# A change to a kernel

A Trainium2 kernel in Tile. Each change is traced through the code before it is run; then its result is given, and at the end why.

## The inputs

From the reference program:

~~~python
D_MODEL = 1024
BATCH = 1
SEQ = 512
DEPTH = 1
MEM_LEN = 256
ML_HEADS = 4
ML_DQK = 64
ML_DV = 128
ML_CONV = 4
ML_CHUNK = 64
ML_W = ML_HEADS * ML_DV
ML_QK_W = 2 * ML_HEADS * ML_DQK
RW_HEADS = 8
RW_DH = 64
RW_W = RW_HEADS * RW_DH
RW_DECAY_LORA = 64
RW_AAA_LORA = 64
RW_GATE_LORA = 128
RW_IN_W = 3 * RW_W + RW_DECAY_LORA + RW_AAA_LORA + RW_GATE_LORA
RW_SIZES = (RW_W, RW_W, RW_W, RW_DECAY_LORA, RW_AAA_LORA, RW_GATE_LORA)
RW_GN_EPS = 64e-5
CA_HEADS = 4
CA_DH = 128
CA_W = CA_HEADS * CA_DH
N_BRANCH = 3
IN_SIZES = (ML_QK_W, ML_W, ML_W, ML_HEADS, ML_HEADS, RW_IN_W, CA_W, N_BRANCH * D_MODEL)
D_IN = sum(IN_SIZES)
N_EXPERTS = 32
TOP_K = 4
D_FF = 1024
SWIGLU_LIMIT = 7.0
SWIGLU_ALPHA = 1.702
MOE_BLOCK = 128
DN_ALPHA = (2 * DEPTH) ** 0.25
DN_BETA = (8 * DEPTH) ** -0.25
LN_EPS = 1e-5
kernel_name = 'hybrid_mlstm_rwkv7_xattn_moe_deepnorm'
~~~

The reference program's inputs, by name, type and shape:

~~~text
x: float32 [1, 512, 1024]
mem: float32 [1, 256, 1024]
ln_in_g: float32 [1024]
ln_in_b: float32 [1024]
mem_ln_g: float32 [1024]
mem_ln_b: float32 [1024]
w_in: float32 [1, 1024, 6920]
ml_conv_w: float32 [1, 4, 512]
ml_conv_b: float32 [1, 512]
ml_ig_b: float32 [1, 4]
ml_fg_b: float32 [1, 4]
ml_norm_g: float32 [1, 512]
rw_mu: float32 [1, 1792]
rw_w0: float32 [1, 512]
rw_w_up: float32 [1, 64, 512]
rw_a0: float32 [1, 512]
rw_a_up: float32 [1, 64, 512]
rw_g_up: float32 [1, 128, 512]
rw_kk: float32 [1, 512]
rw_ka: float32 [1, 512]
rw_rk: float32 [1, 8, 64]
rw_ln_g: float32 [1, 512]
rw_ln_b: float32 [1, 512]
ca_w_kv: float32 [1, 1024, 1024]
gate_b: float32 [1, 3072]
w_br_ml: float32 [1, 512, 1024]
w_br_rw: float32 [1, 512, 1024]
w_br_ca: float32 [1, 512, 1024]
w_o: float32 [1, 1024, 1024]
ln1_g: float32 [1, 1024]
ln1_b: float32 [1, 1024]
router_w: float32 [1, 1024, 32]
router_b: float32 [1, 32]
w_gu: float32 [1, 32, 1024, 2048]
b_gu: float32 [1, 32, 2048]
w_dn: float32 [1, 32, 1024, 1024]
b_dn: float32 [1, 32, 1024]
ln2_g: float32 [1, 1024]
ln2_b: float32 [1, 1024]
~~~

## The kernel

This version passes the check below. Parts that the changes do not touch are left out, as marked.

~~~python
from contextlib import ExitStack
import numpy as np
import concourse.bass as bass
import concourse.bacc as bacc
import concourse.tile as tile
from concourse import mybir
from concourse._compat import with_exitstack
from concourse.bass_utils import run_bass_kernel_spmd
from concourse.masks import make_identity
F32 = mybir.dt.float32
F32R = mybir.dt.float32r
I32 = mybir.dt.int32
# ... lines 13 to 18 left out
DS = bass.ds
D = 1024
S = 512
M = 256
NE = 32
DFF = 1024
P = 128
# ... lines 26 to 41 left out
MANUAL = dict(engines={mybir.EngineType.PE})
# ... lines 43 to 46 left out
def kernel_fn(ctx, tc, A, out, dbg=None, upto=99):
    nc = tc.nc
    V, G, SC, PE = nc.vector, nc.gpsimd, nc.scalar, nc.tensor
# ... lines 50 to 53 left out
    wr = wrs.enter_context(tc.tile_pool(name="wr", bufs=1, side="right"))
# ... lines 55 to 63 left out
    def act(o, i, f, bias=0.0, scale=1.0, **kw):
        return SC.activation(o, i, f, bias=bias, scale=scale, **kw)
    def split(H, L, src):
        act(H, src, AF.Copy)
        V.tensor_tensor(L, src, H.bitcast(F32), op=OP.subtract)
    def mm3(ps, l, r, start, stop):
        PE.matmul(ps, l[1], r[0], start=start, stop=False)
        PE.matmul(ps, l[0], r[0], start=False, stop=False)
        PE.matmul(ps, l[0], r[1], start=False, stop=stop)
# ... lines 73 to 85 left out
    min_ = [ld.tile([P, D], F32, name="min", tag="xin", bufs=6) for _ in range(2)]
    xin = [ld.tile([P, D], F32, name="xin", tag="xin", bufs=6) for _ in range(4)]
# ... lines 88 to 91 left out
    G.memset(ones, 1.0)
    mhalf = const.tile([P, 16], F32, name="mhalf")
    G.memset(mhalf, -0.5)
    ident = const.tile([P, P], F32, name="ident")
    make_identity(nc, ident)
    def rsq(o, var, eps, n):
        G.tensor_scalar(o, var, eps, None, op0=OP.add)
        G.tensor_tensor(o, o, mhalf[:, 0:n], op=OP.pow)
# ... lines 100 to 109 left out
        V.tensor_scalar(dst, src, s[0], s[1], op0=OP.subtract, op1=OP.mult)
# ... lines 111 to 114 left out
    G.iota(idx_pm, pattern=[[1, P]], base=0, channel_multiplier=-1, allow_small_or_imprecise_dtypes=True)
    pcol = const.tile([P, 1], F32, name="pcol")
    G.iota(pcol, pattern=[[0, 1]], base=0, channel_multiplier=1, allow_small_or_imprecise_dtypes=True)
    frow = const.tile([P, P], F32, name="frow")
    G.iota(frow, pattern=[[1, P]], base=0, channel_multiplier=0, allow_small_or_imprecise_dtypes=True)
    def pv(name, i=0, n=1):
        return par[:, POFF[name] + i:POFF[name] + i + n]
    class Order:
# ... lines 123 to 125 left out
        def spawn(self, *gens):
            for g in gens:
                self.live.append([g, self.now])
# ... lines 129 to 134 left out
        def prep(self, i):
            while self.prepped <= i and self.prepped < len(self.units):
# ... lines 137 to 164 left out
                if self.due(x[1]):
                    try:
                        w = next(x[0])
                        x[1] = self.now + w if isinstance(w, (int, float)) else w
                    except StopIteration:
                        self.live.remove(x)
                    return True
            return False
        def run(self, until=None, drain=False):
            while (self.live if not (until or drain) else
                   drain and (self.live or self.pos < len(self.units)) or until and until not in self.done):
                if self.step() or self.stream():
                    continue
                t = [x[1] for x in self.live if isinstance(x[1], (int, float))]
                t += [self.done[x[1]] + 1.0 for x in self.live if isinstance(x[1], str) and x[1] in self.done]
                assert t, ("stuck", [x[1] for x in self.live], self.pos)
                self.now = max(self.now, min(t))
    S_ = Order()
    def bcast(t, ap):
        n = ap.shape[-1]
        nc.gpsimd.dma_start(t, bass.AP(tensor=ap.tensor, offset=ap.offset, ap=[[0, P], [1, n]]))
        return t
    spawn, run, done = S_.spawn, S_.run, S_.done
    def mm(o, l, r, start=True, stop=True):
        S_.cost(o, l, r)
        PE.matmul(o, l, r, start=start, stop=stop)
    def tr(o, i, idn):
        S_.cost(o, i, idn)
        PE.transpose(o, i, idn)
    def m3(ps, l, r, start, stop):
        mm(ps, l[1], r[0], start, False)
        mm(ps, l[0], r[0], False, False)
        mm(ps, l[0], r[1], False, stop)
    yes = lambda: True
    def unit(name, src, c0, x, evac, n=S, ready=yes, K=D):
        kt = K // P
        w = 1024 // kt
        def load():
            raw = wr.tile([P, kt, w], F32, name="wraw", tag="wraw", bufs=WB)
            nc.sync.dma_start(raw, src[:, c0:c0 + w].rearrange("(k p) c -> p k c", p=P))
            return raw
        def prep():
            raw = early.pop(name, None)
            raw = load() if raw is None else raw
            H = wr.tile([P, kt, w], F32R, name="wH", tag="wH", bufs=2)
            L = wr.tile([P, kt, w], F32R, name="wL", tag="wL", bufs=2)
            split(H, L, raw)
            return H, L
        def go(u):
            H, L = u["w"]
            xx = x()
            for q in range(0, w, P):
                ps = mmps()
                for k in range(kt):
                    m3(ps[:, 0:n], (H[:, k, q:q + P], L[:, k, q:q + P]),
                       (xx[0][:, k, :], xx[1][:, k, :]), k == 0, k == kt - 1)
                    if k % 2 and k < kt - 1:
                        yield 1
                g = evac(ps[:, 0:n], q // P)
                if g is not None:
                    spawn(g)
                if q + P < w:
                    yield 1
        S_.units.append(dict(name=name, prep=prep, run=go, ready=ready, load=load))
# ... lines 229 to 235 stand in the diff
    qk_d, v_d, og_d = keep("qk_d", (4, S)), keep("v_d", (4, 4, P)), keep("og_d", (4, S))
    gt_d, hc_d = keep("gt_d", (8, S)), keep("hc_d", (4, S))
    mr_d, bs_d = (dram.tile([n, S], F32, name=f"rows{n}") for n in (4, 8))
    def spt(name="spt"):
        return sp.tile([P, S], F32, name=name, tag="sp", bufs=5)
    def spill(dst, t):
        nc.gpsimd.dma_start(dst, t)
    xnT = (xnp.tile([P, 8, S], F32R, name="xnH"), xnp.tile([P, 8, S], F32R, name="xnL"))
    mnT = (mnp.tile([P, 8, M], F32R, name="mnH"), mnp.tile([P, 8, M], F32R, name="mnL"))
    xa_d = dram.tile([S, D], F32, name="xa_d")
    def ln_T(tiles, dst, g, b, k):
        n = len(tiles) * P
        tp = tps()
        for i, t in enumerate(tiles):
            tr(tp[:, i * P:(i + 1) * P], t[:, k * P:(k + 1) * P], ident)
        f = ld.tile([P, 512], F32, name="xf", tag="xf", bufs=3)
        act(f[:, 0:n], tp[:, 0:n], AF.Identity, bias=pv(b, k), scale=pv(g, k))
        act(dst[0][:, k, :], f[:, 0:n], AF.Copy)
        V.tensor_tensor(dst[1][:, k, :], f[:, 0:n], dst[0][:, k, :].bitcast(F32), op=OP.subtract)
    ommu = const.tile([P, 14], F32, name="ommu")
    omka = const.tile([P, 4], F32, name="omka")
    hsel = sp.tile([P, 4, 8], F32, name="hsel")
    before = const.tile([P, P], F32, name="before")
    cum = sp.tile([P, P], F32, name="cum")
    scmask = sp.tile([P, P], F32, name="scmask")
    id64 = sp.tile([P, 64], F32, name="id64")
    def consts_a():
        tp = tps()
        tr(tp[:, 0:32], pin[0], ident[0:32, 0:32])
        act(par[:, 0:32], tp[:, 0:32], AF.Copy)
    def consts_b():
        tp = tps()
        tr(tp[:, 0:NPAR - 32], pin[1], ident[0:NPAR - 32, 0:NPAR - 32])
        act(par[:, 32:NPAR], tp[:, 0:NPAR - 32], AF.Copy)
        V.tensor_scalar(ommu, pv("rw_mu", 0, 14), -1.0, 1.0, op0=OP.mult, op1=OP.add)
        V.tensor_scalar(omka, pv("rw_ka", 0, 4), -1.0, 1.0, op0=OP.mult, op1=OP.add)
        V.tensor_scalar(before, idx_pm, 0.0, None, op0=OP.is_gt)
        V.tensor_scalar(cum, idx_pm, 0.0, None, op0=OP.is_ge)
        pmod = const.tile([P, 1], F32, name="pmod")
        V.tensor_scalar(pmod, pcol, 64.0, -64.0, op0=OP.is_ge, op1=OP.mult)
        V.tensor_tensor(pmod, pmod, pcol, op=OP.add)
        V.tensor_scalar(scmask[:, 0:64], frow[:, 0:64], pmod, None, op0=OP.is_gt)
        V.tensor_scalar(scmask[:, 64:128], frow[:, 0:64], pmod, None, op0=OP.is_ge)
        V.tensor_scalar(id64, frow[:, 0:64], pmod, None, op0=OP.is_equal)
        pdiv = const.tile([P, 1], F32, name="pdiv")
        V.tensor_scalar(pdiv, pcol, 64.0, None, op0=OP.is_ge)
        for j in range(4):
            V.tensor_scalar(hsel[:, j, :], frow[:, 0:8], -2.0 * j, pdiv, op0=OP.add, op1=OP.is_equal)
    flags = {}
    def ln_x():
        yield LX[0]
        s = []
        for i, t in enumerate(xin):
            mu, rs = ln_stats(t, ld)
            nm = ld.tile([P, 1], F32, name="nm", tag="nm", bufs=4)
            G.tensor_scalar(nm, mu, rs, -1.0, op0=OP.mult, op1=OP.mult)
            s.append((t, rs, nm))
            yield LX[1]
            if i:
                t, rs, nm = s[i - 1]
                act(t, t, AF.Identity, bias=nm, scale=rs)
                yield LX[2]
        t, rs, nm = s[3]
        act(t, t, AF.Identity, bias=nm, scale=rs)
        yield LX[3]
        for k in range(8):
            ln_T(xin, xnT, "ln_in_g", "ln_in_b", k)
            if k == 0:
                gB, bB = (bcast(ld.tile([P, D], F32, name=n, tag="xin", bufs=6), a)
# ... lines 305 to 308 left out
        for i in (2, 0, 3, 1):
            e = V if i < 2 else G
# ... lines 311 to 316 left out
    def ev_km(j):
        def ev(ps, _):
            t = spt()
            act(t[:, 0:M], ps, AF.Copy)
            spill(km_d[:, j, :], t[:, 0:M])
        return ev
    def ev_vm(j):
        def ev(ps, _):
            t = spt()
            act(t[:, 0:M], ps, AF.Copy)
            def post():
# ... lines 328 to 332 left out
                act(u[:, 0:M], tp[:, 0:M], AF.Copy)
# ... lines 334 to 349 left out
    for k in range(8):
# ... lines 351 to 353 left out
        if k == 3:
            S_.prep(1)
            params(nc.sync, [n for n, _ in PARAMS if n not in first])
    spawn(ln_x())
    run()
    run(until="vm3")
# ... lines 360 to 376 left out
    G.memset(fgb, 0.0)
# ... lines 378 to 380 left out
    G.memset(ZT, 0.0)
# ... lines 382 to 387 left out
    def tmp(n, bufs=2):
# ... lines 389 to 391 left out
    for i in range(2):
        G.memset(shs[i][:, 0:1], 0.0)
        G.memset(ws[i][:, :, 0:1], 0.0)
    def shift(dst, ps, j):
        sh = shs[j % 2]
        act(sh[:, 1:], ps, AF.Copy, scale=pv("rw_mu", j))
        V.scalar_tensor_tensor(dst, ps, ommu[:, j:j + 1], sh[:, 0:S], op0=OP.mult, op1=OP.add)
    def ev_wdad(ps, _):
        shift(wdad, ps, 12)
        act(wdad[0:64, :], wdad[0:64, :], AF.Tanh)
    def ev_gd(ps, _):
# ... lines 403 to 408 left out
    G.memset(oneh, 0.0)
    G.memset(oneh[:, :, 0:1], 1.0)
    ops_ = {}
    def ev_rk(n, j):
        def ev(ps, _):
# ... lines 414 to 417 left out
    def ev_vr(j):
        return lambda ps, _: shift(vF[:, j, :], ps, 8 + j)
# ... lines 420 to 426 left out
    def front(j):
# ... lines 428 to 430 left out
        act(sq, k, AF.Square, scale=pv("rw_kk", j))
        ps = tps()
        mm(ps, lr[64:128, j * P:(j + 1) * P], wdad[64:128, :])
        act(a, ps, AF.Sigmoid, bias=pv("rw_a0", j))
        ps = tps()
# ... lines 436 to 443 left out
        act(w[:, :, 1:65], w[:, :, 1:65], AF.Exp, scale=-EH)
        act(rin, rin, AF.Ln)
        act(rin, rin, AF.Exp, scale=-0.5)
# ... lines 447 to 460 left out
        V.tensor_tensor(kn, kn, a, op=OP.mult)
# ... lines 462 to 465 left out
        V.tensor_tensor(k, k, a, op=OP.mult)
# ... lines 467 to 471 left out
        for pb in range(2):
# ... lines 473 to 478 left out
            act(AT[:, :, 2 * j + pb, :], tp[:, 0:256].rearrange("p (i t) -> p i t", i=4), AF.Copy)
# ... lines 480 to 482 left out
        if j == 0:
            act(bs, bps[0:8, :], AF.Copy)
# ... lines 485 to 489 left out
    def ev_plain(dst, j, f, **kw):
        def ev(ps, _):
# ... lines 492 to 495 left out
    def ev_conv(j):
        def ev(ps, _):
            xp = sp.tile([P, S + 3], F32, name="xp", tag="xp")
            G.memset(xp[:, 0:3], 0.0)
            act(xp[:, 3:], ps, AF.Copy)
# ... lines 501 to 509 left out
    def ev_v(h):
        def ev(ps, _):
            t = spt()
            act(t, ps, AF.Copy)
            def post():
# ... lines 515 to 519 left out
                act(u, tp, AF.Copy)
# ... lines 521 to 525 left out
    def gate_prep():
        wg = wr.tile([P, 8, P], F32, name="wg", tag="wraw", bufs=WB)[:, :, 0:8]
# ... lines 528 to 532 left out
        for a, b in ((0, 0), (32, 4)):
            split(wgH[:, :, a:a + 4], wgL[:, :, a:a + 4], wg[:, :, b:b + 4])
# ... lines 535 to 537 left out
        ps = mmps()
# ... lines 539 to 545 left out
    def ml_gates(gr):
# ... lines 547 to 551 left out
        act(tg.rearrange("p a b -> p (a b)"), tp[:, 0:144], AF.Copy)
# ... lines 553 to 557 left out
        act(y, ab, AF.Exp, scale=-1.0)
        V.tensor_scalar(den, y, 2.0, None, op0=OP.add)
        V.reciprocal(den, den)
        V.tensor_tensor(z, y, den, op=OP.mult)
        V.tensor_tensor(z2, z, z, op=OP.mult)
# ... lines 563 to 567 left out
        V.tensor_tensor(sr, sr, z, op=OP.mult)
        V.scalar_tensor_tensor(lf, f, 0.0, sr, op0=OP.min, op1=OP.subtract)
# ... lines 570 to 577 left out
        V.tensor_tensor(at_, ig, Bt, op=OP.subtract)
# ... lines 579 to 588 left out
        act(em, em, AF.Exp, scale=-1.0)
# ... lines 590 to 592 left out
    for j in range(4):
        unit(f"cq{j}", w_in, C_CA + j * P, X_, ev_plain(qc_d, j, AF.Copy))
    S_.units.append(dict(name="ifg", prep=gate_prep, run=gate_run, ready=yes))
# ... lines 596 to 602 left out
    def gate_units(b, js):
        def ev(j):
            def f(ps, _):
# ... lines 606 to 612 left out
        for j in js:
            unit(f"gt{b}{j}", w_in, C_GATE + b * D + j * P, X_, ev(j), ready=yes if b == 2 else has("lt"))
    def branch(b, w, q):
        def ev(ps, jj):
            j = 2 * q + jj
            g = gts.pop((b, j), None)
# ... lines 619 to 633 left out
    def heads():
# ... lines 635 to 638 left out
        act(hselT.rearrange("a b c -> a (b c)"), tp[0:8, :], AF.Copy)
# ... lines 640 to 647 left out
    def inverse():
# ... lines 649 to 680 left out
        for cp in range(2):
            lo, hi = 64 * cp, 64 * cp + 32
            for b in range(2):
# ... lines 684 to 687 left out
                act(Y[hi:hi + 32, 16 * b:16 * b + 16, :], ps[hi:hi + 32, :].rearrange("p (a b) -> p a b", a=16), AF.Copy)
                yield IY
        for cp in range(2):
            lo, hi = 64 * cp, 64 * cp + 32
            for b in range(2):
# ... lines 693 to 696 left out
                act(ZT[lo:lo + 32, 16 * b:16 * b + 16, 32:64], ps[lo:lo + 32, :].rearrange("p (a b) -> p a b", a=16),
                    AF.Copy, scale=-1.0)
# ... lines 699 to 705 left out
    def ca_scores(hd, ps):
        for i in range(4):
# ... lines 708 to 714 left out
            act(p, s[:, 0:M], AF.Exp, bias=mx, scale=csc, accum_out=sm)
            V.reciprocal(sm, sm)
            V.tensor_scalar(p, p, sm, None, op0=OP.mult)
            ps.append(p)
            yield CY
    def ca_out(hd, ps):
        pT = cap.tile([P, 2, S], F32, name="pT", tag="pT", bufs=2)
        for m in range(2):
# ... lines 723 to 725 left out
            act(pT[:, m, :], tp, AF.Copy)
# ... lines 727 to 731 left out
        act(f, o, AF.Copy)
# ... lines 733 to 759 left out
    def operands():
        for c in range(8):
# ... lines 762 to 777 left out
            if cp == 0:
# ... lines 779 to 782 left out
                act(PB[:, :, 0:64], t2.rearrange("p (h t) -> p h t", h=8), AF.Copy)
# ... lines 784 to 786 left out
                UVs = [qp.tile([P, 8, 64], F32, name="UV", tag="UV", bufs=4) for _ in range(2)]
                for q in range(2):
                    act(UVs[q][64 * q:64 * q + 64, :, :], t3[64 * q:64 * q + 64, :].rearrange("p (h t) -> p h t", h=8), AF.Copy)
# ... lines 790 to 795 left out
            act(QKt, t1, AF.Copy)
# ... lines 797 to 799 left out
            act(PB[t0:t0 + 64, :, 64:128], bv[t0:t0 + 64, :].rearrange("p (h t) -> p h t", h=8), AF.Copy)
            yield 1.0
            Wn = qp.tile([P, 8, 64], F32, name="Wn", tag="Wn", bufs=2)
            for b in range(2):
# ... lines 804 to 808 left out
                act(Wn[u0:u0 + 64, 4 * b:4 * b + 4, :], w3[:, :, 0:64], AF.Copy, scale=-1.0)
# ... lines 810 to 827 left out
    def normed(i, ops):
        on = qp.tile([P, 8, 64], F32, name="on", tag="on", bufs=2)
        for pb in range(2):
            act(on[:, pb:8:2, :], ops[pb][:, 0:256].rearrange("p (j v) -> p j v", j=4), AF.Copy)
# ... lines 832 to 841 left out
        V.tensor_tensor(on, on, rs.unsqueeze(2).to_broadcast([P, 8, 64]), op=OP.mult)
# ... lines 843 to 846 left out
        act(oT[:, :, i * P:(i + 1) * P], tp.rearrange("p (j t) -> p j t", j=4), AF.Copy)
        prog["on"] = i + 1
        yield 1.0
    def states():
        St = None
        for c in range(8):
# ... lines 853 to 856 left out
            SM, UV, QKt, RT, MT = ch.pop(c)
            if c < 7:
# ... lines 859 to 866 left out
                act(Sn.rearrange("p j v -> p (j v)"), sn[:, 0:256], AF.Copy)
            if cp == 0:
                ops = [psum.tile([P, 512], F32, name="ops", tag="o", bufs=2) for _ in range(2)]
# ... lines 870 to 890 left out
    def gated():
        h = htile()
        for j in range(4):
# ... lines 894 to 897 left out
            split(h[0][:, j, :], h[1][:, j, :], oT[:, j, :])
# ... lines 899 to 923 left out
    G.memset(info.bitcast(F32), 0.0)
# ... lines 925 to 929 left out
    x1_d = dram.tile([S + 1, D], F32, name="x1_d")
    acc_d = dram.tile([S + 1 + P, D], F32, name="acc_d")
    def load(b, src):
        h, ts = htile(), []
        for j in range(4):
            ts.append(spt())
            nc.gpsimd.dma_start(ts[j], src[:, j, :])
        yield HY
        for j in range(4):
            split(h[0][:, j, :], h[1][:, j, :], ts[j])
# ... lines 940 to 949 left out
    def ml_weights(hd, W):
# ... lines 951 to 953 left out
        for i in range(4):
# ... lines 955 to 959 left out
            act(e[:, t0:], e[:, t0:], AF.Exp, scale=-1.0)
            w0 = woff[i] + t0
            V.tensor_tensor(W[:, w0:woff[i] + S], e[:, t0:], kq[:, t0:], op=OP.mult)
            G.affine_select(W[:, w0:w0 + P], W[:, w0:w0 + P], pattern=[[1, P]], compare_op=OP.is_ge,
                            fill=0.0, base=0, channel_multiplier=-1)
            yield 0.7
    def ml_out(hd, W, hn):
# ... lines 967 to 969 left out
        of = mq.tile([P, 4, P], F32, name="of", tag="of", bufs=1)
        for t in range(4):
# ... lines 972 to 974 left out
            act(of[:, t, :], o[:, 0:128], AF.Copy)
# ... lines 976 to 990 left out
    def ml_end(hd, hn, h):
# ... lines 992 to 996 left out
        split(h[0][:, hd, :], h[1][:, hd, :], f)
        yield 0.5
    def ml():
# ... lines 1000 to 1008 left out
        for n in range(6):
# ... lines 1010 to 1012 left out
            if 0 <= n - 1 < 4:
                hns[n - 1] = mq.tile([P, 4, P], F32, name="hn", tag="hn", bufs=2)
                yield from ml_out(n - 1, Ws.pop(n - 1), hns[n - 1])
            if n - 2 >= 0:
# ... lines 1017 to 1019 left out
                yield from ml_end(n - 2, hns.pop(n - 2), h)
        hs[0] = h
        flags["h0"] = 1
    def router():
# ... lines 1024 to 1027 left out
        G.memset(z, 0.0)
# ... lines 1029 to 1040 left out
                mm(o, ones, w[:, k, :], start=k == 0, stop=k == 7)
        V.tensor_tensor(c0, c0, tp[:, 0:NE], op=OP.add)
        V.tensor_scalar(c1, tp[:, 64:64 + NE], -1.0, None, op0=OP.mult)
    with tc.manual_schedule(**MANUAL):
        spawn(ml(), load(2, hc_d), router())
        run()
    mls.close()
    wos = [ctx.enter_context(ExitStack()) for _ in range(2)]
    wo = {}
    for n in (1, 0):
        p = wos[n].enter_context(tc.tile_pool(name=f"wop{n}", bufs=1))
        wo[n] = [p.tile([P, 8, 512], F32R, name=f"wo{t}{n}") for t in "HL"]
    def wo_unit(n, q):
        def prep():
            raw = wr.tile([P, 8, P], F32, name="wraw", tag="wraw", bufs=WB)
            c = n * 512 + q * P
            nc.sync.dma_start(raw, A["w_o"][0][:, c:c + P].rearrange("(k p) c -> p k c", p=P))
            split(wo[n][0][:, :, q * P:(q + 1) * P], wo[n][1][:, :, q * P:(q + 1) * P], raw)
        S_.units.append(dict(name=f"wo{n}{q}", prep=prep, run=lambda u: iter(()), ready=yes))
    def w_ml(q):
        branch(0, A["w_br_ml"][0], q)
        for j in (2 * q, 2 * q + 1):
            wo_unit(j // 4, j % 4)
    for q in range(4):
        gate_units(0, range(2 * q + (q > 0), min(2 * q + 3, 8)))
        w_ml(q)
    def y_split():
        nonlocal yH, yL
        yield "gt07"
        yH = xnp.tile([P, 8, S], F32R, name="yH", tag="xnH")
        yL = xnp.tile([P, 8, S], F32R, name="yL", tag="xnL")
        for q in range(4):
            yield f"br0{q}"
            for j in (2 * q, 2 * q + 1):
                split(yH[:, j, :], yL[:, j, :], yT[:, j, :])
    yH = yL = None
    spawn(y_split())
    with tc.manual_schedule(**MANUAL):
        run(drain=True)
    starts = ctx.enter_context(ExitStack())
    starts.enter_context(tc.manual_schedule())
    wrs.close()
    late = ctx.enter_context(tc.tile_pool(name="late", bufs=1, side="right"))
    xr = late.tile([P, 4, D], F32, name="xr")
    xrs = [xr[:, i, :] for i in range(4)]
    for i in range(4):
        nc.sync.dma_start(xrs[i], xa_d[i * P:(i + 1) * P, :])
    bHL = late.tile([P, 1536], F32R, name="bHL")
    rings = [ctx.enter_context(tc.tile_pool(name="ring", bufs=1, side="right"))]
    raws, todo = [], []
    slots = list(range(RB + RB2 + 1))
    def source(it):
        if it[0] == "G":
            _, job, n, b = it
            return job["wgu"][b * 512:(b + 1) * 512, n * 512:(n + 1) * 512]
        return it[1]["wdn"][it[2] * 256:(it[2] + 1) * 256, :]
    def fetch():
        src = source(todo.pop(0))
        n = src.shape[0] // P
        i = slots.pop(0)
        slots.append(i)
        if i < RB + RB2:
            raw = rings[i >= RB].tile([P, n, 2048 // n], F32, name="eraw", tag="eraw", bufs=RB2 if i >= RB else RB)
        else:
# ... lines 1105 to 1111 stand in the diff
        for e in range(NE + 1):
            job, last = jobs[e] if e < NE else None, jobs[e - 1] if e else None
            g = [("G", job, n, b) for n in range(4) for b in range(2)] if job else []
            if e == 0:
                plan += g[0:2] + [("E",)] + g[2:3] + [("F",)] + g[3:4] + [("S", 2)] + g[4:6] + [("I", 2)] + g[6:7]
            else:
                plan += [("S", e + 2)] + g[0:2] + [("T", last)] + g[2:3] + [("I", e + 2)]
                plan += [("D", last, q) for q in range(4)] + ([("Y",)] if e == NE - 1 else []) + g[3:7]
            plan += ([("R",)] if e == 1 else []) + ([("X", jobs[e + 1])] if e + 1 < NE else []) + g[7:]
        return jobs, plan
    bts = ctx.enter_context(ExitStack())
    bt = bts.enter_context(tc.tile_pool(name="bt", bufs=1, side="right"))
    braw = bt.tile([P, 1536], F32, name="braw")
    nc.gpsimd.dma_start(braw[0:32, :], A["b_gu"][0][:, 0:1536])
    nc.gpsimd.dma_start(braw[64:96, 0:512], A["b_gu"][0][:, 1536:2048])
    nc.gpsimd.dma_start(braw[64:96, 512:1536], A["b_dn"][0])
    jobs, plan = expert_plan()
    todo += [it for it in plan if it[0] in "GD"]
    for _ in range(RB):
        fetch()
    yx = yp.tile([P, 4, D], F32, name="yx", tag="yT")
    hT = [yx[:, i, :].rearrange("p (k t) -> p k t", k=8) for i in range(2)]
    g1, b1 = bcast(yx[:, 2, :], A["ln1_g"][0]), bcast(yx[:, 3, :], A["ln1_b"][0])
    cps = psum.tile([P, 512], F32, name="cps", tag="mm", bufs=3)
    st, wps, mvs, rss, ohs = {}, {}, {}, {}, {}
    def wo_half(i, n, ks=range(8)):
        if ks[0] == 0:
            wps[i, n] = psum.tile([P, 512], F32, name="wo", tag="o", bufs=2)
        for k in ks:
            mm3(wps[i, n], (yH[:, k, i * P:(i + 1) * P], yL[:, k, i * P:(i + 1) * P]),
                (wo[n][0][:, k, :], wo[n][1][:, k, :]), k == 0, k == 7)
    def add_half(i, n):
        h = xrs[i][:, n * 512:(n + 1) * 512]
        V.scalar_tensor_tensor(h, h, ALPHA, wps.pop((i, n)), op0=OP.mult, op1=OP.add)
        if n == 0:
            st[i] = late.tile([P, 2, 6], F32, name="st", tag="st", bufs=4)
        V.bn_stats(st[i][:, n, :], h)
    def stats(i):
        mvs[i] = late.tile([P, 2], F32, name="mv", tag="mv", bufs=2)
        V.bn_aggr(mvs[i], st[i].rearrange("p a b -> p (a b)"))
        rss[i] = late.tile([P, 1], F32, name="rs", tag="rs", bufs=2)
        rsq(rss[i], mvs[i][:, 1:2], LN_EPS, 1)
    def turned(i, b):
        tp = tps()
        for k in range(4):
            PE.transpose(tp[:, k * P:(k + 1) * P], xrs[i][:, (4 * b + k) * P:(4 * b + k + 1) * P], ident)
        act(hT[i % 2][:, 4 * b:4 * b + 4, :].rearrange("p k t -> p (k t)"), tp, AF.Copy)
    def logits(i):
        wps["l", i] = ps = mmps("logits")
        for k in range(8):
            PE.matmul(ps[:, 0:NE], hT[i % 2][:, k, :], rwt[:, k, :], start=k == 0, stop=k == 7)
    def choose(i):
        l = lg[:, i, :]
        V.scalar_tensor_tensor(l, c1, mvs[i][:, 0:1], wps.pop(("l", i))[:, 0:NE], op0=OP.mult, op1=OP.add)
        V.scalar_tensor_tensor(l, l, rss[i], c0, op0=OP.mult, op1=OP.add)
        V.max(v8[:, i, :], l)
        V.max_index(i8[:, i, :], v8[:, i, :], l)
        V.tensor_copy(ixf[:, i, :], i8[:, i, 0:4])
        V.tensor_tensor(gt4[:, i, :], v8[:, i, 0:4], v8[:, i, 0:1].to_broadcast([P, 4]), op=OP.subtract)
        act(gt4[:, i, :], gt4[:, i, :], AF.Exp, accum_out=gs[:, i:i + 1])
        oh = ohs[i] = late.tile([P, 4, NE], F32, name="oh", tag="oh", bufs=4)
        V.tensor_tensor(oh, frow[:, 0:NE].unsqueeze(1).to_broadcast([P, 4, NE]),
                        ixf[:, i, :].unsqueeze(2).to_broadcast([P, 4, NE]), op=OP.is_equal)
        V.tensor_reduce(mask[:, i, :], oh.rearrange("p j e -> p e j"), axis=AX.X, op=OP.add)
    def places(i):
        o = cps[:, i * NE:(i + 1) * NE]
        PE.matmul(o, before, mask[:, i, :], start=True, stop=i == 0)
        if i:
            PE.matmul(o, ones, msum[:, i - 1, :], start=False, stop=True)
# ... lines 1181 to 1185 left out
    def gates(i, eng=G):
        oh = ohs.pop(i)
# ... lines 1188 to 1194 left out
    def x1_rows(i):
        x = xrs[i]
        if i < 3:
            ln_hat(x, x, (mvs[i][:, 0:1], rss[i]))
            G.tensor_tensor(x, x, g1, op=OP.mult)
            G.tensor_tensor(x, x, b1, op=OP.add)
        else:
            V.scalar_tensor_tensor(x, x, mvs[i][:, 0:1], g1, op0=OP.subtract, op1=OP.mult)
            V.scalar_tensor_tensor(x, x, rss[i], b1, op0=OP.mult, op1=OP.add)
    def keep_x1(i):
        nc.sync.dma_start(x1_d[1 + i * P:1 + (i + 1) * P, :], xrs[i])
        nc.sync.dma_start(acc_d[1 + i * P:1 + (i + 1) * P, :], xrs[i])
        if i == 1:
            fetch()
    turns = {}
    def turn(name, tiles):
        turns[name] = turns.get(name, -1) + 1
        return tiles[turns[name] % len(tiles)]
    def pick(eng, Sx, i, pos, base=0):
        if base:
            eng.tensor_scalar(Sx[:, i, :], frow, float(base), pos, op0=OP.add, op1=OP.is_equal)
        else:
            eng.tensor_scalar(Sx[:, i, :], frow, pos, None, op0=OP.is_equal)
    def rows_of(tb):
        f = ep.tile([P, 1], F32, name="tf", tag="tf", bufs=4)
        ii = ep.tile([P, 2], I32, name="ti", tag="ti", bufs=4)
        V.tensor_scalar(f, tb, 0.5, None, op0=OP.is_lt)
        V.scalar_tensor_tensor(ii[:, 0:1], f, BIG, tb, op0=OP.mult, op1=OP.add)
        V.scalar_tensor_tensor(ii[:, 1:2], f, dumrow, tb, op0=OP.mult, op1=OP.add)
        return ii
    def gate_of(tb):
        g = ep.tile([P, 2], F32, name="tg", tag="tg", bufs=4)
        V.tensor_copy(g[:, 0:1], tb[:, 0:1])
        V.tensor_tensor(g[:, 1:2], g[:, 0:1], tb[:, 1:2], op=OP.add)
        return g[:, 1:2]
    def tables(eng, Sx, pos, inf, base):
        for i in range(4):
            pick(eng, Sx, i, pos(i), base)
        yield
        tb = tps("tb")
        for i in range(4):
            PE.matmul(tb[:, 0:4], Sx[:, i, :], inf(i), start=i == 0, stop=i == 3)
        yield rows_of(tb[:, 0:1]), gate_of(tb[:, 1:3])
    def gather(gi):
        xg = turn("xg", xgs)
        G.indirect_dma_start(xg, None, x1_d[:, :], bass.IndirectOffsetOnAxis(ap=gi, axis=0),
                             bounds_check=S, oob_is_err=False)
        return xg
    def transposed(t, o):
        for b in range(2):
            tp = tps()
            for k in range(4):
                PE.transpose(tp[:, k * P:(k + 1) * P], t[:, (4 * b + k) * P:(4 * b + k + 1) * P], ident)
            split(o[0][:, 4 * b:4 * b + 4, :].rearrange("p k t -> p (k t)"),
                  o[1][:, 4 * b:4 * b + 4, :].rearrange("p k t -> p (k t)"), tp)
        return o
    def high():
        raw = raws.pop(0)
        H = ep.tile(list(raw.shape), F32R, name="eH", tag="eH", bufs=LH + 1)
        act(H, raw, AF.Copy)
        return raw, H
    def rest(raw, H, eng=V):
        L = ep.tile(list(H.shape), F32R, name="eL", tag="eL", bufs=LL + 1)
        eng.tensor_tensor(L, raw, H.bitcast(F32), op=OP.subtract)
        return H, L
# ... lines 1260 to 1276 stand in the diff
        V.tensor_scalar(gl, pv2[:, :, 0], 7.0, None, op0=OP.min)
        V.tensor_scalar(ln, pv2[:, :, 1], 7.0, -7.0, op0=OP.min, op1=OP.max)
# ... lines 1279 to 1297 stand in the diff
        y = y_
        for n in range(2):
            act(y[:, n * 512:(n + 1) * 512], job["pd"][n], AF.Copy, scale=job["gate"])
        G.indirect_dma_start(acc_d[:, :], bass.IndirectOffsetOnAxis(ap=job["si"], axis=0), y, None,
                             bounds_check=S + P, oob_is_err=True, compute_op=OP.add)
    def turned_back(SxT, Sx):
        tp = tps()
        for i in range(4):
            PE.transpose(tp[:, i * P:(i + 1) * P], Sx[:, i, :].bitcast(F32), ident)
        act(SxT.rearrange("p i t -> p (i t)"), tp, AF.Copy)
    def gated_rows(job, yy):
# ... lines 1309 to 1327 stand in the diff
            for f in list(later):
                if f:
                    f.pop(0)()
                if not f:
# ... lines 1332 to 1344 stand in the diff
                it[1]["hT"] = transposed(it[1]["h"], ops[2])
            elif it[0] == "X":
                it[1]["x"] = transposed(it[1]["xg"], turn("x", ops[0:2]))
            else:
                do[it[0]](*it[1:])
    steps = {}
    def select(eng, e):
        jobs[e]["sel"] = turn("sel", sels)
        eng.tensor_scalar(jobs[e]["sel"], ones, id32[:, e:e + 1], None, op0=OP.mult)
    def first(e, eng=G):
        if e < NE:
            jobs[e]["Sx"] = turn("Sx", Sxs)
            steps[e] = tables(eng, jobs[e]["Sx"], lambda i: posm[:, i, e:e + 1], lambda i: info[:, i, e, :], 0)
            next(steps[e])
            select(eng, e)
    def second(e):
        if e < NE:
            ii, jobs[e]["gate"] = next(steps.pop(e))
            jobs[e]["si"] = ii[:, 1:2]
            jobs[e]["xg"] = gather(ii[:, 0:1])
    big = rt.tile([P, 2], F32, name="big")
    trips = rt.tile([P, 1], I32, name="trips")
    pos_d = dram.tile([P, 4, NE], F32, name="pos_d")
    inf_d = dram.tile([P, 4, NE, 4], F32, name="inf_d")
    id_d = dram.tile([P, NE], F32, name="id_d")
    def rounds():
        tot = tps("tot")
        PE.matmul(tot[:, 0:NE], ones, msum[:, 3, :], start=True, stop=True)
        V.tensor_reduce(big[:, 0:1], tot[:, 0:NE], axis=AX.X, op=OP.max)
        V.tensor_scalar(big[:, 1:2], big[:, 0:1], float(CAP), None, op0=OP.is_gt)
        V.tensor_copy(trips, big[:, 1:2])
        nc.gpsimd.dma_start(pos_d[:, :, :], posm)
        nc.gpsimd.dma_start(inf_d[:, :, :, :], info.bitcast(F32))
        nc.gpsimd.dma_start(id_d[:, :], id32)
    id32 = late.tile([P, NE], F32, name="id32")
    for r in range(0, P, 32):
        V.tensor_copy(id32[r:r + 32, :], ident[r:r + 32, r:r + 32])
    dumrow = late.tile([P, 1], F32, name="dumrow")
    V.tensor_scalar(dumrow, pcol, float(S + 1), None, op0=OP.add)
    Sx0 = late.tile([P, 4, P], F32R, name="Sx0")
# ... lines 1385 to 1393 stand in the diff
    for _ in range(RB2):
        fetch()
    wo_half(0, 1)
    add_half(0, 1)
    stats(0)
    wo_half(1, 1)
    turned(0, 0)
    turned(0, 1)
    x1_rows(0)
    add_half(1, 1)
    stats(1)
    wo_half(2, 1, range(4))
    logits(0)
    turned(1, 0)
    turned(1, 1)
    choose(0)
    keep_x1(0)
    x1_rows(1)
    wo_half(2, 1, range(4, 8))
    logits(1)
    places(0)
    add_half(2, 1)
    stats(2)
    wo_half(3, 1, range(3))
    turned(2, 0)
    turned(2, 1)
    choose(1)
    x1_rows(2)
    keep_x1(1)
    wo_half(3, 1, range(3, 6))
    places(1)
    for i in range(2):
        pick(V, Sx0, i, posm[:, i, 0:1])
    logits(2)
    turned(3, 0)
    choose(2)
    keep_x1(2)
    wo_half(3, 1, range(6, 8))
    add_half(3, 1)
    stats(3)
    places(2)
    turned(3, 1)
    wos[1].close()
    ep = ctx.enter_context(tc.tile_pool(name="ep", bufs=1))
    xhH = xnp.tile([P, 32, P], F32R, name="xhH", tag="xnH")
    xhL = xnp.tile([P, 32, P], F32R, name="xhL", tag="xnL")
    ops = [(xhH[:, 8 * i:8 * i + 8, :], xhL[:, 8 * i:8 * i + 8, :]) for i in range(3)]
    Sxs = [xhH[:, 24 + 4 * i:28 + 4 * i, :] for i in range(2)]
    sels = [xhL[:, 24 + i, :] for i in range(4)]
    xgs = [yx[:, i, :] for i in range(2)]
    gls = [(yx[:, 2, 512 * i:512 * i + 256], yx[:, 2, 512 * i + 256:512 * i + 512]) for i in range(2)]
    h_, y_ = yx[:, 3, :], ep.tile([P, D], F32, name="y")
    highs.append(high())
    x1_rows(3)
    keep_x1(3)
    logits(3)
    choose(3)
    pick(V, Sx0, 2, posm[:, 2, 0:1])
    places(3)
    pick(V, Sx0, 3, posm[:, 3, 0:1])
    tb = tps("tb")
    for i in range(4):
        PE.matmul(tb[:, 0:2], Sx0[:, i, :], info[:, i, 0, 0:4:3], start=i == 0, stop=i == 3)
    ii = rows_of(tb[:, 0:1])
    jobs[0]["si"], jobs[0]["xg"] = ii[:, 1:2], gather(ii[:, 0:1])
    select(V, 0)
    slots.insert(1, RB + RB2 + 1)
    ahead()
    for i in range(4):
        gates(i)
    def late_gates():
        first(1)
    def late_tables():
        tb = tps("tb")
        for i in range(4):
            PE.matmul(tb[:, 0:2], Sx0[:, i, :], info[:, i, 0, 1:3], start=i == 0, stop=i == 3)
        jobs[0]["gate"] = gate_of(tb)
        second(1)
    fins = []
    def ending():
        fins.extend(rings[1].tile([P, 2, D], F32, name="fin", tag="eraw", bufs=RB2) for _ in range(3))
        for i in range(4):
            nc.sync.dma_start(fins[i // 2][:, i % 2, :], acc_d[1 + i * P:1 + (i + 1) * P, :])
        for i, n in enumerate(("ln2_g", "ln2_b")):
            bcast(fins[2][:, i, :], A[n][0])
        jobs[-1]["SxT"] = xhL[:, 28:32, :]
        turned_back(jobs[-1]["SxT"], jobs[-1]["Sx"])
    work(plan, dict(S=first, I=second, R=rounds, E=late_gates, F=late_tables, Y=ending))
    fin = [fins[i // 2][:, i % 2, :] for i in range(4)]
    ln = {}
    def added(i):
        ln[i] = [(mmps if i % 2 else tps)("fs") for _ in range(2)]
        for n in range(2):
            PE.matmul(ln[i][n], ident, fin[i][:, n * 512:(n + 1) * 512], start=True, stop=False)
    def summed(i):
        ps = ln[i]
        st = ep.tile([P, 2, 6], F32, name="st", tag="st", bufs=4)
        for n in range(2):
            combined(ps[n], jobs[-1], i, n, False)
            V.bn_stats(st[:, n, :], ps[n])
        mv = ep.tile([P, 2], F32, name="mv", tag="mv", bufs=4)
        V.bn_aggr(mv, st.rearrange("p a b -> p (a b)"))
        rs = ep.tile([P, 2], F32, name="rs", tag="rs", bufs=4)
        rsq(rs[:, 0:1], mv[:, 1:2], LN_EPS / ALPHA ** 2, 1)
        G.tensor_scalar(rs[:, 1:2], mv[:, 0:1], rs[:, 0:1], -1.0, op0=OP.mult, op1=OP.mult)
        if i % 2 == 0:
            ln["o"] = rings[0].tile([P, 2, D], F32, name="last", tag="eraw", bufs=RB)
        ln[i] = ln["o"][:, i % 2, :]
        for n in range(2):
            act(ln[i][:, n * 512:(n + 1) * 512], ps[n], AF.Identity, bias=rs[:, 1:2], scale=rs[:, 0:1])
    def ended(i):
        for n in range(2):
            c = slice(n * 512, (n + 1) * 512)
            o = ln[i][:, c]
            V.tensor_tensor(o, o, fins[2][:, 0, c], op=OP.mult)
            (G if i == 0 or i < 3 and n == 0 else V).tensor_tensor(o, o, fins[2][:, 1, c], op=OP.add)
            if i == 3:
                nc.sync.dma_start(out[0, i * P:(i + 1) * P, c], o)
        if i < 3:
            nc.sync.dma_start(out[0, i * P:(i + 1) * P, :], ln[i])
    def last_norm(between=lambda: None):
        added(0)
        between()
        for i in range(5):
            if i < 4:
                summed(i)
            if i < 3:
# ... lines 1521 to 1527 stand in the diff
        with tc.For_i(0, NE, 1) as e:
            pe = ep.tile([P, 4], F32, name="pe", tag="pe")
            nc.sync.dma_start(pe, pos_d[:, :, DS(e, 1)].rearrange("p i e -> p (i e)"))
            ie = ep.tile([P, 4, 4], F32R, name="ie", tag="ie")
            ief = ep.tile([P, 4, 4], F32, name="ief", tag="ief")
            nc.sync.dma_start(ief, inf_d[:, :, DS(e, 1), :].rearrange("p i e c -> p (i e) c"))
            V.tensor_copy(ie, ief)
            ide = ep.tile([P, 1], F32, name="ide", tag="ide")
            nc.sync.dma_start(ide, id_d[:, DS(e, 1)])
            sel = turn("sel", sels)
            V.tensor_scalar(sel, ones, ide, None, op0=OP.mult)
            for base in range(CAP, S, CAP):
                t = tables(V, Sxs[0], lambda i: pe[:, i:i + 1], lambda i: ie[:, i, :], base)
                next(t)
                ii, gg = next(t)
                job = dict(wgu=A["w_gu"][0, DS(e, 1)].rearrange("e k c -> (e k) c"),
                           wdn=A["w_dn"][0, DS(e, 1)].rearrange("e k c -> (e k) c"),
                           sel=sel, gate=gg, xg=gather(ii[:, 0:1]), SxT=Sxs[1], past=True)
                p = ([("X", job)] + [("G", job, n, b) for n in range(4) for b in range(2)] + [("T", job)] +
                     [("D", job, q) for q in range(4)])
# ... lines 1548 to 1554 stand in the diff
                        combined(ps, job, i, n, True)
                        V.tensor_tensor(o, o, ps, op=OP.add)
        with tc.manual_schedule():
            last_norm()
_INS = ["x", "mem", "ln_in_g", "ln_in_b", "mem_ln_g", "mem_ln_b", "w_in", "ml_conv_w", "ml_conv_b", "ml_ig_b",
        "ml_fg_b", "ml_norm_g", "rw_mu", "rw_w0", "rw_w_up", "rw_a0", "rw_a_up", "rw_g_up", "rw_kk", "rw_ka",
        "rw_rk", "rw_ln_g", "rw_ln_b", "ca_w_kv", "gate_b", "w_br_ml", "w_br_rw", "w_br_ca", "w_o", "ln1_g",
        "ln1_b", "router_w", "router_b", "w_gu", "b_gu", "w_dn", "b_dn", "ln2_g", "ln2_b"]
def kernel(**inputs):
    nc = bacc.Bacc("TRN2", target_bir_lowering=False, num_devices=1)
    arrays = {}
    aps = {}
    for n in _INS:
        a = np.ascontiguousarray(np.asarray(inputs[n]))
        arrays[f"in_{n}_dram"] = a
        aps[n] = nc.dram_tensor(f"in_{n}_dram", a.shape, mybir.dt.from_np(a.dtype), kind="ExternalInput").ap()
    out = nc.dram_tensor("out_0_dram", (1, S, D), F32, kind="ExternalOutput").ap()
    with tile.TileContext(nc) as tc:
        kernel_fn(tc, aps, out)
    r = run_bass_kernel_spmd(nc, [arrays], core_ids=[0])
    return r.results[0]["out_0_dram"]
~~~

## The check

Each version is built for the chip and then run in the instruction-level simulator with its race detector on. The run must end, and the outputs must be finite and agree with the reference within bounds. A version can fail by a data race, a semaphore race, a deadlock, NaN or inf, wrong values, a read of memory that it has not written, or a refusal by the build. The simulator fills memory that was never written with NaN and refuses most reads of bytes that still belong to an earlier tile. Tile gives a tile its slot at its first write; tiles of one tag take their slots in the order in which the code first writes them, while other ready work may be reordered; a deadlock over slots is found when the kernel is built.

## Change 1, to the kernel above

~~~diff
--- before.py
+++ after.py
@@ -229,7 +229,7 @@
     early = {}
     w_in = A["w_in"][0]
     LX = (1.0, 1.0, 1.0, 1.5)
-    WB, RB, RB2, LH, LL = 3, 5, 4, 2, 1
+    WB, RB, RB2, LH, LL = 3, 6, 5, 3, 2
     def keep(name, n):
         return dram.tile([P] + list(n), F32, name=name, tag=name)
     km_d, vm_d, qc_d = keep("km_d", (4, M)), keep("vm_d", (2, 512)), keep("qc_d", (4, S))
@@ -1105,7 +1105,8 @@
             i = 2 * (i - RB - RB2)
             raw = xr[:, i:i + 2, :] if n == 2 else xr[:, i:i + 2, :].rearrange("p a (b c) -> p (a b) c", b=2)
         nc.sync.dma_start(raw, src.rearrange("(k p) c -> p k c", p=P))
-        raws.append(raw)
+        for j in range(0, n, n // 2):
+            raws.append(raw[:, j:j + n // 2, :])
     def expert_plan():
         jobs = [dict(wgu=A["w_gu"][0, e], wdn=A["w_dn"][0, e]) for e in range(NE)]
         plan = [("X", jobs[0])]
@@ -1260,17 +1261,17 @@
     def biased(ps, sel, n):
         r, c = 64 * (n // 3), n % 3 * 512
         PE.matmul(ps, sel[r:r + 64, :], bHL[r:r + 64, c:c + 512], start=True, stop=False)
-    def up(job, n, b, w):
-        if b == 0:
+    def up(job, n, b, j, w):
+        if b == 0 and j == 0:
             job["ps"] = mmps("gu")
             biased(job["ps"], job["sel"], n)
             if n == 0:
                 job["h"] = h_
         ps, x = job["ps"], job["x"]
-        for k in range(4):
-            kk = 4 * b + k
+        for k in range(2):
+            kk = 4 * b + 2 * j + k
             mm3(ps, (x[0][:, kk, :], x[1][:, kk, :]), (w[0][:, k, :], w[1][:, k, :]), False, kk == 7)
-        if b == 0:
+        if kk < 7:
             return None
         pv2 = ps.rearrange("p (c two) -> p c two", two=2)
         gl, ln = turn("gl", gls)
@@ -1279,19 +1280,18 @@
         job["left"] = [lambda: act(gl, gl, AF.Gelu_apprx_sigmoid),
                        lambda: V.scalar_tensor_tensor(job["h"][:, n * 256:(n + 1) * 256], ln, 1.0, gl, op0=OP.add, op1=OP.mult)]
         return job["left"]
-    def down(job, q, w):
-        if q == 0:
+    def down(job, q, j, w):
+        if q == 0 and j == 0:
             job["pd"] = [mmps("dn") if job.get("past") else psum.tile([P, 512], F32, name="dn", tag="o", bufs=2)
                          for _ in range(2)]
             for n in range(2):
                 biased(job["pd"][n], job["sel"], 4 + n)
         hT = job["hT"]
-        for k in range(2):
-            kk = 2 * q + k
-            for n in range(2):
-                mm3(job["pd"][n], (hT[0][:, kk, :], hT[1][:, kk, :]),
-                    (w[0][:, k, n * 512:(n + 1) * 512], w[1][:, k, n * 512:(n + 1) * 512]), False, kk == 7)
-        if q < 3:
+        kk = 2 * q + j
+        for n in range(2):
+            mm3(job["pd"][n], (hT[0][:, kk, :], hT[1][:, kk, :]),
+                (w[0][:, 0, n * 512:(n + 1) * 512], w[1][:, 0, n * 512:(n + 1) * 512]), False, kk == 7)
+        if kk < 7:
             return
         if "SxT" in job:
             return
@@ -1309,19 +1309,19 @@
         job["yy"] = yy
         for n in range(2):
             c = slice(n * 512, (n + 1) * 512)
-            act(yy[:, 0, c], job["pd"][n], AF.Copy, scale=job["gate"])
-            V.scalar_tensor_tensor(yy[:, 1, c], job["pd"][n], job["gate"], yy[:, 0, c].bitcast(F32),
+            act(yy[0][:, c], job["pd"][n], AF.Copy, scale=job["gate"])
+            V.scalar_tensor_tensor(yy[1][:, c], job["pd"][n], job["gate"], yy[0][:, c].bitcast(F32),
                                    op0=OP.mult, op1=OP.subtract)
     def combined(ps, job, i, n, start):
         for t in range(2):
-            PE.matmul(ps, job["SxT"][:, i, :], job["yy"][:, t, n * 512:(n + 1) * 512], start=start and t == 0, stop=t == 1)
+            PE.matmul(ps, job["SxT"][:, i, :], job["yy"][t][:, n * 512:(n + 1) * 512], start=start and t == 0, stop=t == 1)
     highs, lows, later = [], [], []
     def ahead():
         while raws and len(highs) + len(lows) <= LH:
             highs.append(high())
         while highs and len(lows) <= LL:
             lows.append(rest(*highs.pop(0)))
-        while todo and len(raws) + len(highs) < len(slots):
+        while todo and (len(raws) + len(highs) + 1) // 2 < len(slots):
             fetch()
     def work(plan, do):
         def follow():
@@ -1332,13 +1332,14 @@
                     later.remove(f)
         for it in plan:
             if it[0] in "GD":
-                ahead()
-                follow()
-                ahead()
-                w = lows.pop(0)
-                f = up(*it[1:], w) if it[0] == "G" else down(*it[1:], w)
-                if f:
-                    later.append(f)
+                for j in range(2):
+                    ahead()
+                    follow()
+                    ahead()
+                    w = lows.pop(0)
+                    f = up(*it[1:], j, w) if it[0] == "G" else down(*it[1:], j, w)
+                    if f:
+                        later.append(f)
             elif it[0] == "T":
                 while it[1]["left"]:
                     it[1]["left"].pop(0)()
@@ -1385,9 +1386,8 @@
     for i in range(4):
         wo_half(i, 0)
         add_half(i, 0)
-        if i < 2:
-            r = 64 * i
-            split(bHL[r:r + 32, :], bHL[r + 32:r + 64, :], braw[r:r + 32, :])
+        r, c = 64 * (i // 2), slice(i % 2 * 768, i % 2 * 768 + 768)
+        split(bHL[r:r + 32, c], bHL[r + 32:r + 64, c], braw[r:r + 32, c])
     bts.close()
     wos[0].close()
     rings.append(ctx.enter_context(tc.tile_pool(name="ring2", bufs=1, side="right")))
@@ -1521,7 +1521,8 @@
                 added(i + 1)
             if i:
                 ended(i - 1)
-    last_norm(lambda: gated_rows(jobs[-1], rings[1].tile([P, 2, D], F32R, name="yy", tag="eraw", bufs=RB2)))
+    yy = rings[1].tile([P, 2, D], F32R, name="yy", tag="eraw", bufs=RB2)
+    last_norm(lambda: gated_rows(jobs[-1], [yy[:, 0, :], yy[:, 1, :]]))
     starts.close()
     slots[:] = range(RB)
     with tc.For_i(0, nc.values_load(trips[0:1, 0:1], min_val=0, max_val=1), 1):
@@ -1548,7 +1549,7 @@
                 todo.extend(it for it in p if it[0] in "GD")
                 work(p, {})
                 turned_back(job["SxT"], Sxs[0])
-                gated_rows(job, ep.tile([P, 2, D], F32R, name="eL", tag="eL", bufs=LL + 1))
+                gated_rows(job, [ep.tile([P, D], F32R, name="eL", tag="eL", bufs=LL + 1) for _ in range(2)])
                 for i in range(4):
                     for n in range(2):
                         ps, o = tps(), fin[i][:, n * 512:(n + 1) * 512]
~~~

### Trace

1. The hunks in order.
 - Constants: RB 5→6, RB2 4→5, LH 2→3, LL 1→2. These set `bufs` of `eraw` (two rings), `eH`, `eL`, and the length of `slots`.
 - `fetch`: one DMA per tile, then two half views into `raws`.
 - `up`: new index `j`, two `kk` per call, bias on `b == 0 and j == 0`.
 - `down`: new `j`, one `kk` per call, `w[..][:, 0, ..]`.
 - `gated_rows`, `combined`: `yy` is a list of two.
 - `ahead`: outstanding count is in halves, rounded up.
 - `work`: two passes per G or D item.
 - `bHL`: four split pieces of 768 columns.
 - The last `yy` tile is made outside the lambda; the overflow loop takes two `[P, D]` tiles of tag `eL`.

2. Half views. A G source has 512 rows, so n = 4 and `raw` is [P,4,512]; `range(0, 4, 2)` gives rows 0:2 and 2:4. A D source has 256 rows, n = 2, `raw` [P,2,1024]; `range(0, 2, 1)` gives 0:1 and 1:2. In `high`, H takes [P,2,512] or [P,1,1024], 4096 bytes either way. The xr view for n = 4 is also three-dimensional and slices alike.

3. Do indices cover each k once? G: `kk = 4*b + 2*j + k`: b=0,j=0 gives 0,1; b=0,j=1 gives 2,3; b=1,j=1 gives 6,7. `w[0][:, k, :]` has k in 0,1 and holds row block 2j+k of that half. D: `kk = 2*q + j` runs 0..7, and column half n reads n*512 of 1024. Stop falls at kk == 7 in both. The bias matmul alone has `start=True`, once per bank per group, so later matmuls add to set bits; the Trainium skill's PSUM page gives that rule.

4. Does `fetch` hand out a slot still needed? `slots` holds 0..11. RB = 6 fetches take 0..5, RB2 = 5 take 6..10, and the one in `keep_x1(1)` takes 11: i = 2*(11-11) = 0, so xr[:,0:2], whose stores were just written. Then 12 goes in at position 1: [0,12,1,...,11]. There are 24 halves; one is in `highs` before the first `ahead`. That call raises highs to 4 (raws 20), moves 3 to lows (highs 1), then (20+1+1)//2 = 11 < 13 fetches slot 0, 12 < 13 fetches slot 12, and 13 stops. Slot 0's two halves are both past `rest`. Slot 12 is i = 2, xr[:,2:4]; `keep_x1(3)` and `turned(3, ...)` come earlier, and Tile orders the overwrite after them.

5. Odd counts. Suppose 25 halves remain: the oldest tile still has one unread half, and 26//2 = 13 blocks the fetch. With 24, 25//2 = 12 permits one, and the oldest tile is wholly read. Halves leave in order, so the rounded count is the true number of tiles held.

6. Can `eH` or `eL` starve? `high()` runs only when highs+lows ≤ 3, making at most 4, with `bufs` 4. `rest` runs when lows ≤ 2, making 3, with `bufs` 3. The popped `w` has all its matmuls written before the next `ahead`. Every slot wait therefore points to earlier instructions; no cycle appears.

7. Deferred work. `up` returns `left` at kk == 7 only, and `follow` now runs per half, so Gelu and the product land earlier. Could job e's n=0 product overwrite `h_` before `("T", last)` reads it? In the plan g[0:2] precede T. The list is appended after g1's j=1, and no `follow` comes before T; the next one belongs to g2's j=0. The `left` of n=3 of the last job is drained by `follow` or by T. The read of `h_` stays first.

8. Ring tail. There are 32*12 = 384 tiles. Index f ≥ 12 uses position (f-12)%13; f = 383 gives 371%13 = 7, slot 6. After `Y` nine tiles remain (5 G, 4 D), f = 375..383: slots 11,0,12,1,2,3,4,5,6. All are already fetched, since ten outstanding is below 13. In ring2 only slot 6 is pending; the three `fins` take the places of 7, 8, 9 (f = 371..373, consumed), and `yy` that of slot 10. Five buffers hold this exactly.

9. `yy` outside the lambda: Tile gives the slot at the first write, which is still in `gated_rows`, after `fins`. The second `last_norm()` reads `jobs[-1]["yy"]` again. In the overflow loop `slots[:] = range(RB)` holds 0..5, all `i < RB`, so the fetches write only ring 0 and `yy` and `fins` survive.

10. Overflow pass: 12 tiles per base. The first `ahead` fetches six (13//2 = 6 stops), the second lifts and splits, then (8+1+1)//2 = 5 < 6 fetches one. At the end lows is empty; `gated_rows` takes two of three `eL` buffers, each 4 KiB and F32R like the tag's others. `combined` indexes `[t][:, ...]` for both forms. Both halves are written before their matmuls.

11. `bHL`: i = 0..3 gives r = 0,0,64,64 and columns 0:768, 768:1536 twice. All rows and columns are covered before `bts.close()`. `braw` rows 0:32 are loaded to 1536, and rows 64:96 by 0:512 and 512:1536. The subtract's two inputs both start at partition r, the same quadrant; start partition r+32 for the output is as legal as any quadrant start.

12. Space, per partition. Rings grow 72→88 KiB (+16). `eH` falls 24→16 and `eL` 16→12 (-12). The final phase is +4 KiB. In the phase with ring2, `wop1` (32 KiB) and no `ep`, growth is +16; the old `ep` needed over 44 KiB where `wop1` had 32, so that phase had over 12 KiB more room. If the final phase fits, this one does. With both `wop` pools and `bt`: 48+6+64 = 118 KiB against 88+33 = 121 at the end, again no worse. Printed final tiles: rings 88, `ep` about 33, `xn` pair 32, `yx` 16, `late` about 26.5, near 196 KiB of roughly 208. The `const` and `rt` tiles, partly left out, must fit in about 12 KiB; the visible ones look like 9 to 10. The total cannot be formed, so this stays the open doubt.

13. Weighing: no order, count or index is broken on the printed lines. The riskiest new access is the DMA into a ring slot whose second half might still be unread; `(len(raws) + len(highs) + 1) // 2 < len(slots)` closes it. What remains is a build refusal for space, possible but not shown. The forecast is a pass.

Verdict before the run: it passes the check (chance of passing: 78 in 100).

### Result

The version passed the check.

## Why change 1 passed

A near version deadlocked:

~~~text
DeadlockException: Deadlock detected!
Tile eL_17180 (needed by I-17105, BassTileLoopBlock from kernel.py::1528) is waiting for a slot of tag 'eL' (without tag= or offset=, a tile's tag is its name) of pool 'ep' (bufs=3); only 2 of that tag's slots are held (by eL_16977, eL_16978), but this control-flow block can't start until as many are free as its body uses.
If the tiles on a line above must be live at the same time, raise bufs= for their tag or give some of them another tag.
  line 1572, in kernel: with tile.TileContext(nc) as tc:
~~~

From that version to this one:

~~~diff
--- before.py
+++ after.py
@@ -1522,5 +1522,6 @@
             if i:
                 ended(i - 1)
-    last_norm(lambda: gated_rows(jobs[-1], [ep.tile([P, D], F32R, name="eL", tag="eL", bufs=LL + 1) for _ in range(2)]))
+    yy = rings[1].tile([P, 2, D], F32R, name="yy", tag="eraw", bufs=RB2)
+    last_norm(lambda: gated_rows(jobs[-1], [yy[:, 0, :], yy[:, 1, :]]))
     starts.close()
     slots[:] = range(RB)
~~~

The weakest place is the life of `jobs[-1]["yy"]`. `combined` reads it in the first `last_norm` and again in the `last_norm()` inside the conditional loop, so Tile must keep it across the expert loop.

The near version put it in two `[P, D]` tiles of tag `eL`, which has `LL + 1` = 3 buffers. The expert loop's body uses all three, and this control-flow block cannot start until that many are free. The message supplies this rule: it names `eL_16977` and `eL_16978` as holders, and `eL_17180` as needed by the loop block. That these two are the halves of `yy` is likely, since the message gives no role; the one differing hunk fits it.

Here `yy = rings[1].tile(...)` takes an `eraw` buffer of ring 1. With `slots[:] = range(RB)` the loop's fetches satisfy `i < RB` and use ring 0 only, and "last" is also in ring 0. Ring 1 holds it: at the tail slot 6 is pending, `fins` take three buffers and `yy` one, which is all `RB2` = 5. All three `eL` buffers are then free for the loop. The two `eL` tiles in the loop's own `gated_rows` belong to the body.

Half-tile fetching holds through `(len(raws) + len(highs) + 1) // 2 < len(slots)`.

The trace in hindsight. The forecast was right. Step 9 decided it: `yy` is read again by the second `last_norm()` and sits in ring 1, which the loop never fills; step 8 showed that ring 1 has a buffer for it.

The recount agrees: 24 halves, 20 in `raws` after the first lift, 11 then 12 fetch and 13 stops; 384 tiles, the last in slot 6.

Step 6 tested slot waits between instructions and did not state the block-entry rule that the near version broke; steps 9 and 10 still supply the facts that satisfy it.

Step 12 left space open because parts of `const` and `rt` are left out. The completed build settles that the kernel fits. No chip run is shown.

To carry over. When a tile is used both before and after a Tile control-flow block but not in it, check that its tag still has as many free buffers as the tiles first written in the block's body use. Check this again when such a tile moves to another tag or `bufs` changes.
